# A change to a kernel

A Trainium2 kernel in raw Bass. Each change is traced through the code before it is run; then its result is given, and at the end why.

## The inputs

From the reference program:

~~~python
D_MODEL = 1024
BATCH = 1
SEQ = 1024
DEPTH = 1
BRANCH_WIDTH = D_MODEL // 2
N_BRANCHES = 4
CHUNK = 64
CONV_WIDTH = 4
NORM_EPS = 1e-6
HGRN_HEADS = 4
HGRN_EXPAND = BRANCH_WIDTH // HGRN_HEADS
HGRN_FDIM = HGRN_HEADS * HGRN_EXPAND
HGRN_VDIM = BRANCH_WIDTH
HGRN_VHEAD = HGRN_VDIM // HGRN_HEADS
SSD_DINNER = BRANCH_WIDTH
SSD_HEADDIM = 64
SSD_HEADS = SSD_DINNER // SSD_HEADDIM
SSD_GROUPS = 2
SSD_HPG = SSD_HEADS // SSD_GROUPS
SSD_STATE = 64
SSD_CONV_DIM = SSD_DINNER + 2 * SSD_GROUPS * SSD_STATE
GLA_HEADS = 4
GLA_KDIM = BRANCH_WIDTH // 2
GLA_VDIM = BRANCH_WIDTH
GLA_HEAD_K = GLA_KDIM // GLA_HEADS
GLA_HEAD_V = GLA_VDIM // GLA_HEADS
GLA_GATE_RANK = 16
GLA_GATE_NORMALIZER = 16.0
LRU_WIDTH = BRANCH_WIDTH
LRU_BLOCKS = 8
LRU_BLOCK = LRU_WIDTH // LRU_BLOCKS
LRU_C = 8.0
D_FF = ((8 * D_MODEL // 3 + 255) // 256) * 256
D_IN = sum(IN_SPLITS)
F32 = jnp.float32
_first_inputs = first_inputs
_narrow_inputs = first_inputs
DEPTH_2 = 2
D_HEAD = 64
GRID_W = 64
def setup_inputs(seed=0):
    out = dict(first_inputs(seed))
    for name, value in second_inputs(seed + 1).items():
        if name != "x":
            out[name + "_2"] = value
    return out
def setup_inputs(seed=0):
    import zlib
    import numpy as np
    out = dict(_drawn_inputs(seed))
    spreads = {}
    factors = {'gla_gate_b': 3.336,
     'lru_ba': 8.0,
     'lru_bx': 5.877,
     'norm_e_2': 3.571,
     'gq_a_2': 8.0,
     'gk_a_2': 8.0,
     'rpb_a_2': 4.7,
     'gq_b_2': 8.0,
     'gk_b_2': 8.0,
     'g_cq_2': 8.0,
     'g_ckv_2': 7.996,
     'gq_c_2': 8.0,
     'gk_c_2': 8.0,
     'gq_d_2': 21.64,
     'lam_q1_2': 16.159,
     'lam_k1_2': 34.712,
     'lam_k2_2': 42.564,
     'gk_d_2': 8.0,
     'g_sub_d_2': 8.0}
    for name, (base, spread) in spreads.items():
        noise = np.random.default_rng([zlib.crc32(name.encode()), seed]).standard_normal(out[name].shape)
        drawn = base * np.exp(spread * noise) if base else spread * noise
        out[name] = __import__('jax').numpy.asarray(drawn.astype(out[name].dtype))
    for name, factor in factors.items():
        out[name] = (out[name] * factor).astype(out[name].dtype)
    return out
~~~

## The kernel

This version passes the check below. Parts that the changes do not touch are left out, as marked.

~~~python
from contextlib import ExitStack
import itertools
import math
import numpy as np
import concourse.bass as bass
from concourse import mybir
F32 = mybir.dt.float32
F32R = mybir.dt.float32r
I32 = mybir.dt.int32
ALU = mybir.AluOpType
ACT = mybir.ActivationFunctionType
AX = mybir.AxisListType
P = 128
D = 1024
L = 1024
KD = D // P
NT = L // P
EPS = 1e-6
HQ, HF, HI, HG = 0, 512, 1024, 1536
SZ, SX, SDT = 2048, 2560, 3328
GQ, GK, GV, GG, GLR = 3336, 3592, 3848, 4360, 4872
LX, LG, MG = 4888, 5400, 5912
# ... lines 23 to 48 left out
def build(nc, a):
    with ExitStack() as ctx:
# ... lines 51 to 57 left out
        XH = sb("XH", [P, KD, L], F32R)
        ACC = nc.alloc_sbuf_tensor_at("ACC", [P, KD, L], F32, offset=xh_at)
        XL = nc.alloc_sbuf_tensor_at("XL", [P, KD, L], F32R, offset=h_at)
# ... lines 61 to 64 left out
        WR = sb("WR", [P, 4, 8, P])
        WH = sb("WH", [P, 4, 8, P], F32R)
        WL = nc.alloc_sbuf_tensor_at("WL", [P, 4, 8, P], F32R, offset=w_at)
# ... lines 68 to 71 left out
        PS = [ctx.enter_context(nc.psum_tensor(f"ps{i}", [P, L], F32)) for i in range(4)]
# ... lines 73 to 75 left out
        s_dve_step = sem("dve_step")
# ... lines 77 to 85 left out
        s_wsplit = sem("wsplit")
# ... lines 87 to 102 left out
        s_ys = sem("ys")
# ... lines 104 to 120 left out
        gate_out = [sem("gate_out_even"), sem("gate_out_odd")]
# ... lines 122 to 152 left out
        filled = [ctx.enter_context(nc.semaphore(f"filled{i}")) for i in range(4)]
        freed = [ctx.enter_context(nc.semaphore(f"freed{i}")) for i in range(4)]
        w_in = [ctx.enter_context(nc.semaphore(f"w_in{i}")) for i in range(4)]
        def A(i):
            return AR[:, i, :]
# ... lines 158 to 177 left out
        splits = []
        nw = [0]
        nsplit = [0]
        def bank(name):
            return J[name] % 4
        def turn(name):
            return J[name] // 4 + 1
        GU = {}
# ... lines 186 to 188 left out
        KREADY = []
        GROUPS = [(0, 8), (8, 8), (16, 6)]
        RS = [A(23)[:, 544 + 16 * j:560 + 16 * j] for j in range(4)]
        CQ, CK = [8, 9, 4, 5], [10, 11, 6, 7]
# ... lines 193 to 200 stand in the diff
        def weave(main, side):
            main, side = iter(main), iter(side)
            for _ in main:
                next(side, None)
# ... lines 205 to 215 left out
        win, wbr, wout, wfi, wfo = a["w_in"][0], a["w_branch"][0], a["w_out"][0], a["w_ffn_in"][0], a["w_ffn_out"][0]
        wie, woe, wio, woo = a["w_in_e_2"][0], a["w_out_e_2"][0], a["w_in_o_2"][0], a["w_out_o_2"][0]
        wcq, wckv = a["w_cq_b_2"][0], a["w_ckv_b_2"][0]
        def cols(w, c0, m=P, k0=0, nk=8):
            return w[k0 * P:(k0 + nk) * P, c0:c0 + m].rearrange("(k p) c -> p k c", p=P)
        @block.tensor
        def _(pe):
            def opn(name):
                n = njobs[0]
                njobs[0] += 1
                assert name not in J, name
                J[name] = n
                return PS[n % 4], n
            def weight(src, n, m=P, kp=P, nk=8, dup=False):
                w = nw[0]
                nw[0] += 1
                loads.append((src, n, m, kp, nk, dup))
                return w
            def gemm(name, src, rhs, m=P, kp=P, nk=8, dup=False):
                pt, n = opn(name)
                pe.wait_ge(freed[n % 4], n // 4)
                w = weight(src, n, m, kp, nk, dup)
# ... lines 238 to 243 left out
            def two_after_norm(jobs, norm):
# ... lines 245 to 253 left out
                pe.wait_ge(s_wsplit, nsplit[0])
# ... lines 255 to 263 left out
                for k in range(KD):
                    pe.wait_ge(s_xlo[k % 2], t * (KD // 2) + k // 2 + 1)
                    for pt, n, slot in places:
                        for h in range(2):
                            mm = pe.matmul(pt[:, h * 512:h * 512 + 512], WH[:, slot, k, :],
                                           XL[:, k, h * 512:h * 512 + 512], start=False, stop=k == KD - 1,
# ... lines 270 to 272 left out
            def three(pt, slot, m):
                for h in range(2):
                    passes = [(k, WH, XH) for k in range(KD)] + [(k, WL, XH) for k in range(KD)] \
                        + [(k, WH, XL) for k in range(KD)]
                    for i, (k, wp, xp) in enumerate(passes):
                        mm = pe.matmul(pt[0:m, h * 512:h * 512 + 512], wp[:, slot, k, 0:m],
                                       xp[:, k, h * 512:h * 512 + 512], start=i == 0, stop=i == 3 * KD - 1)
                return mm
            def split_gemm(name, src, nk, hi, lo, ready=None):
                pt, n = opn(name)
                pe.wait_ge(freed[n % 4], n // 4)
                w = weight(src, n, P, P, nk)
                splits.append(("weight", w, P, nk))
                nsplit[0] += 1
                pe.wait_ge(s_wsplit, nsplit[0])
                passes = [(k, WH, hi) for k in range(nk)] + [(k, WL, hi) for k in range(nk)] \
                    + [(k, WH, lo) for k in range(nk)]
                for h in range(2):
                    for i, (k, wp, xp) in enumerate(passes):
                        if ready is not None and h == 0:
                            ready(i, k)
                        mm = pe.matmul(pt[:, h * 512:h * 512 + 512], wp[:, w % 4, k, :],
                                       xp(k)[:, h * 512:h * 512 + 512], start=i == 0, stop=i == 3 * nk - 1)
                mm.then_inc(filled[n % 4], 1)
            gates_done = [0]
            def mg():
                g = gates_done[0]
                gates_done[0] += 1
                xgemm(("mg", g), cols(win, MG + g * P))
            def xgemm(name, src, m=P, dup=False):
                pt, n = opn(name)
                pe.wait_ge(freed[n % 4], n // 4)
                w = weight(src, n, m, P, 8, dup)
                splits.append(("weight", w, m, 8))
# ... lines 307 to 312 stand in the diff
                for t in range(NT):
                    mm = pe.transpose(pt[:, t * P:t * P + P], src[:, t * P:t * P + P], IDENT)
                mm.then_inc(filled[n % 4], 1)
            def sums(name, kind, srcs, m=P):
                pt, n = opn(name)
                pe.wait_ge(freed[n % 4], n // 4)
                kinds = (kind,) * len(srcs) if isinstance(kind, str) else kind
                for i in range(4):
                    for j, s in enumerate(srcs):
# ... lines 322 to 329 left out
            def spread(name, roots, heads=1):
                spreads[0] += 1
                pe.wait_ge(s_newton, spreads[0])
                pt, n = opn(name)
# ... lines 334 to 386 left out
            banks = []
# ... lines 388 to 419 left out
            def gla_q(u):
                xgemm(("q", u), cols(win, HQ + u * P if u < 4 else GQ + (u - 4) * P))
            def gla_k(u):
                xgemm(("k", u), cols(win, HF + u * P if u < 4 else GK + (u - 4) * P))
# ... lines 424 to 459 left out
            gla_k(0)
            for u in range(6):
                nh = 1 if u < 4 else 2
                if u == 4:
                    xgemm(("glr",), cols(win, GLR, 16), m=16)
                    spread(("onb", 3, 0), A(22))
                if u < 4:
                    vc, gc = [HI + u * P], [HG + u * P]
                else:
# ... lines 469 to 471 left out
                    vc = [GV + (2 * w + hh) * P for hh in range(2)]
                    gc = [GG + (2 * w + hh) * P for hh in range(2)]
                dk = P // nh
                pe.wait_ge(freed[bank(("q", u))], turn(("q", u)))
                pe.wait_ge(freed[bank(("k", u))], turn(("k", u)))
                for l in range(-1, NLEV):
                    if l == 0 and u < 4:
                        mg()
                    if l >= 0:
# ... lines 481 to 504 stand in the diff
                        elif kind == "v":
                            xgemm(("v", u, hh), cols(win, vc[hh]))
                        else:
                            pe.wait_ge(freed[bank(("v", u, hh))], turn(("v", u, hh)))
                            transposes(("vt", u, hh), A(24))
# ... lines 510 to 516 stand in the diff
                    xgemm(("lx", 0), cols(win, LX))
                pe.wait_ge(freed[bank(("kdt", u))], turn(("kdt", u)))
                vtok = [A(25), A(13)]
                for hh in range(nh):
                    pe.wait_ge(freed[bank(("vt", u, hh))], turn(("vt", u, hh)))
                pt, n = opn(("U", u))
                pe.wait_ge(freed[n % 4], n // 4)
                for t in range(NT - 1):
                    for hh in range(nh):
                        c = slice(t * P, t * P + P)
# ... lines 527 to 534 stand in the diff
                    am = [A(23), A(12)][hh]
                    r = slice(hh * dk, hh * dk + dk)
                    if hh == 1:
                        spread(("onb", u, 0), A(22))
                    pt, n = opn(("o", u, hh))
                    pe.wait_ge(freed[n % 4], n // 4)
                    for t in range(NT):
                        c = slice(t * P, t * P + P)
                        mm = pe.matmul(pt[:, c], vtok[hh][:, c], am[:, c], start=True, stop=t == 0)
# ... lines 544 to 558 stand in the diff
            for f in range(4):
                if f < 3:
                    xgemm(("lx", f + 1), cols(win, LX + (f + 1) * P))
                if f == 0:
                    spread(("onb", 5, 1), A(22))
                    mg()
                pe.wait_ge(s_conv, 6 + f + 1)
                pe.wait_ge(s_bd_in, 64)
                for i, nm in enumerate(("lr", "li")):
                    pt, n = opn((nm, f))
# ... lines 569 to 573 left out
                if f < 3:
                    xgemm(("lg", f + 1), cols(win, LG + (f + 1) * P))
            def run(iters, jobs, first=None, ready={}):
# ... lines 577 to 581 left out
                for k, (ws, _) in enumerate(jobs):
                    for src, nk in ws:
                        body.append((src, n0 + k, nk))
                loads.append(("run", iters, nj, body))
                ns0 = nsplit[0]
                per = sum(rhs is None for _, rhs in jobs)
                if per:
                    splits.extend(("weight", w0 + i * nwt + at, P, 8) for i in range(iters)
                                  for at, (_, rhs) in enumerate(jobs) if rhs is None)
                nsplit[0] += per * iters
                njobs[0] += nj * iters
                nw[0] += nwt * iters
                with pe.Fori(0, iters) as i:
                    w, ns = w0, ns0
                    for k, (ws, rhs) in enumerate(jobs):
# ... lines 597 to 599 left out
                        if rhs is None:
                            ns += 1
                            pe.wait_ge(s_wsplit, i * per + ns)
# ... lines 603 to 608 left out
                        for src, nk in ws:
                            if k in ready:
                                pe.wait_ge(s_ys, ready[k])
# ... lines 612 to 738 left out
            def prep_c(h):
                p = h // 2
                if h % 2:
                    pe.wait_ge(freed[bank(("vc", p))], turn(("vc", p)))
# ... lines 743 to 754 left out
                if h % 2 == 0:
                    src = wckv.rearrange("k (h c) -> k h c", c=128)[:, 2 * p:2 * p + 2, 64:128]
# ... lines 757 to 775 left out
            def attend_windows(ready):
                nu = 32
                base = cnt["unit"]
                for s in range(nu + LAG + 1):
# ... lines 780 to 802 left out
                    if LAG + 1 <= s < nu + LAG + 1:
# ... lines 804 to 809 left out
                        for rr in range(2):
                            r = 2 * u + rr
                            r0 = min(max(r - 4, 0), 8)
                            vt = (A(12 + p % 2) if r0 % 2 == 0 else A(18 + p % 2))
# ... lines 814 to 983 left out
        def _(sp):
# ... lines 985 to 990 left out
            def load(w, src, m, kp, nk, dup):
                dst = WR[:, w % 4]
                if len(src.shape) == 2:
                    dst = dst[0:kp, 0, 0:m]
                elif src.shape[1] == 2 and src.shape[2] == 64:
                    dst = dst[:, 0, :].rearrange("p (h c) -> p h c", h=2)
                elif dup:
                    dst = dst.rearrange("p k (two c) -> p k two c", two=2)[:, 0:nk, 0, :]
                    sp.dma_start(dst, src).then_inc(s_half_in, 16)
                    dst = WR[:, w % 4].rearrange("p k (two c) -> p k two c", two=2)[:, 0:nk, 1, :]
                    sp.wait_ge(s_half_in, 16 * (dups[0] + 1))
                    dups[0] += 1
                else:
                    dst = dst[:, 0:nk, 0:m]
                sp.dma_start(dst, src).then_inc(w_in[w % 4], 16)
            dups = [0]
            w = 0
            for e in loads:
                if e[0] == "run":
                    _, iters, nj, body = e
                    nb = len(body)
                    def issue(i, kk, prev):
                        src, _, nk = body[kk]
                        wm, c0, ii, step, k0 = src(i)
# ... lines 1015 to 1034 left out
                elif e[0] == "gate":
                    g = e[1]
                    if g == 0:
                        sp.wait_ge(s_ys, 16)
                    sp.wait_ge(gate_out[g % 2], 16 * (g // 2 + 1))
# ... lines 1040 to 1043 left out
                else:
                    src, n, m, kp, nk, dup = e
# ... lines 1046 to 1052 left out
        def _(act):
            done = {}
            def tick(sem):
                done[sem.name] = done.get(sem.name, 0) + 1
                return done[sem.name]
# ... lines 1058 to 1063 left out
            def other(function):
                table[0] = ""
                return function
            def seeds(name, x, eps=epsc):
                logs()
                act.wait_ge(filled[bank(name)], turn(name))
                act.activation(x[:, 0:P], PS[bank(name)][:, 0:P], ACT.Ln, bias=eps).then_inc(s_act_step, 1)
                act.wait_ge(s_act_step, tick(s_act_step))
                act.activation(x[:, 0:P], x[:, 0:P], ACT.Exp, scale=-0.5).then_inc(s_seed, 1)
                act.wait_ge(s_seed, tick(s_seed))
# ... lines 1074 to 1087 left out
            def rms(i):
                seeds(("norm", i), A(25), eps2c if i == 3 else epsc)
                for k in range(KD):
                    act.wait_ge(s_normed, norm_turn(i) * KD + k + 1)
                    act.activation(XH[:, k, :], A(8 + k), ACT.Copy).then_inc(s_xhi, 1)
# ... lines 1093 to 1114 left out
            def ssd_silu(k):
                act.wait_ge(s_conv, k + 1)
                act.activation(A(8 + k), A(8 + k), other(ACT.Silu)).then_inc(s_ssd_silu, 1)
# ... lines 1118 to 1139 left out
            act.activation(A(1)[0:8, :], A(1)[0:8, :], other(ACT.Ln), bias=1.0).then_inc(s_dt_ln, 1)
# ... lines 1141 to 1160 left out
            def gate_store(slot):
                g = gates_at[0]
                gates_at[0] += 1
                act.wait_ge(filled[bank(("mg", g))], turn(("mg", g)))
                if g >= 1:
                    act.wait_ge(gate_out[(g - 1) % 2], 16 * ((g - 1) // 2 + 1))
                act.activation(A(slot), PS[bank(("mg", g))][:, :], other(ACT.Sigmoid)).then_inc(freed[bank(("mg", g))], 1)
                act.wait_ge(freed[bank(("mg", g))], turn(("mg", g)))
                act.dma_start(a["gates"][g], A(slot)).then_inc(gate_out[g % 2], 16)
            def gate_landed():
                g = gates_at[0] - 1
                act.wait_ge(gate_out[g % 2], 16 * (g // 2 + 1))
# ... lines 1173 to 1181 left out
            for fz in range(4):
# ... lines 1183 to 1185 left out
                if fz == 2:
                    act.wait_ge(s_ys, 2)
# ... lines 1188 to 1200 left out
            def lru_x(k):
# ... lines 1202 to 1204 left out
                act.activation(A(LX_RAW[k % 2]), PS[bank(("lx", k))][:, :], ACT.Copy)\
                    .then_inc(freed[bank(("lx", k))], 1)
                act.wait_ge(freed[bank(("lx", k))], turn(("lx", k)))
            def lru_gate(k):
                if k >= 2:
                    act.wait_ge(s_ys, 12 + k - 1)
                act.wait_ge(filled[bank(("lg", k))], turn(("lg", k)))
                act.activation(A(LX_GATE[k % 2]), PS[bank(("lg", k))][:, :], other(ACT.Gelu_apprx_tanh))\
                    .then_inc(freed[bank(("lg", k))], 1)
                act.wait_ge(freed[bank(("lg", k))], turn(("lg", k)))
            def block_diagonal():
                act.wait_ge(s_bd_zero, 1)
                bd = A(20).rearrange("p (i f c) -> p i f c", i=2, c=P)
                for i, w in enumerate((a["lru_wa"][0], a["lru_wx"][0])):
# ... lines 1219 to 1221 left out
            def gla_q(u):
                act.wait_ge(filled[bank(("q", u))], turn(("q", u)))
                act.activation(A(16), PS[bank(("q", u))][:, :], other(ACT.Silu) if u < 4 else ACT.Copy,
                               scale=1.0 if u < 4 else 0.125).then_inc(freed[bank(("q", u))], 1)
                act.wait_ge(freed[bank(("q", u))], turn(("q", u)))
            def gla_k(u):
                act.wait_ge(filled[bank(("k", u))], turn(("k", u)))
                t = PS[bank(("k", u))]
                if u < 4:
                    act.activation(A(17), t[:, :], other(ACT.Sigmoid), scale=-1.0).then_inc(s_act_step, 1)
                    act.wait_ge(s_act_step, tick(s_act_step))
                    act.activation(A(18), t[:, :], ACT.Copy)\
                        .then_inc(freed[bank(("k", u))], 1)
                else:
# ... lines 1236 to 1241 stand in the diff
            for u in range(6):
                nh = 1 if u < 4 else 2
                if u == 4:
                    act.wait_ge(filled[bank(("glr",))], turn(("glr",)))
                    act.activation(A(11)[0:16, :], PS[bank(("glr",))][0:16, :], ACT.Copy)\
# ... lines 1247 to 1258 left out
                act.activation(A(19), A(19), other(ACT.Ln), bias=1.0).then_inc(s_lnr, 1)
                act.wait_ge(s_lnr, tick(s_lnr))
                if 1 <= u < 4:
                    gate_store(9)
                for l in range(NLEV):
                    act.wait_ge(s_expo, u * NLEV + l + 1)
                    act.activation(A(XLEV[l % 3]), A(XLEV[l % 3]), ACT.Exp).then_inc(s_expd, 1)
# ... lines 1266 to 1293 stand in the diff
                    act.wait_ge(filled[bank(("o", u, hh))], turn(("o", u, hh)))
                    t = PS[bank(("o", u, hh))]
                    act.activation(A(24), t[:, :], ACT.Copy).then_inc(s_act_step, 1)
# ... lines 1297 to 1300 left out
                    if u < 4 or u == 4 and hh:
                        gla_q(u + 1)
                    elif hh:
# ... lines 1304 to 1312 stand in the diff
                    lru_x(k + 1)
                if k == 0:
                    gate_store(27)
                act.wait_ge(s_ys, 12 + k)
                act.wait_ge(filled[bank(("lr", k))], turn(("lr", k)))
                act.activation(A(18), PS[bank(("lr", k))][:, :], other(ACT.Sigmoid), bias=par("ba", k))\
# ... lines 1319 to 1321 left out
                act.activation(A(19), PS[bank(("li", k))][:, :], other(ACT.Sigmoid), bias=par("bx", k))\
# ... lines 1323 to 1325 left out
                act.activation(A(21), A(18), other(ACT.Tanh), scale=SM[:, 8 + k:9 + k]).then_inc(s_lru_q, 1)
# ... lines 1327 to 1330 left out
                act.activation(A(21), A(21), other(ACT.Sqrt), scale=2.0).then_inc(s_lru_q, 1)
# ... lines 1332 to 1334 left out
            while gates_at[0] < 32:
                gate_store(27 + gates_at[0] % 2)
            reload()
            for b in range(4):
                for k in range(4):
                    act.wait_ge(s_ys, 16)
# ... lines 1341 to 1343 left out
                    act.activation(R(16 + 4 * (b % 2) + k), A(4 * b + k), ACT.Copy).then_inc(s_yhi, 1)
                    act.wait_ge(s_yhi, tick(s_yhi))
            for i in range(KD):
                act.wait_ge(s_acc, 2 * KD + i + 1)
                act.activation(R(i), ACC[:, i, :], ACT.Copy).then_inc(s_mhi, 1)
# ... lines 1349 to 1352 left out
            def hidden_high(t, k):
                nu = J[("ffn_in", t // 8)] + 2 * k + 1
                act.wait_ge(freed[nu % 4], nu // 4 + 1)
                act.activation(R(k), A(26 + t % 2), ACT.Copy).then_inc(s_hidhi, 1)
                act.wait_ge(s_hidhi, tick(s_hidhi))
            for g, (t0, nt) in enumerate(GROUPS):
                for k in range(nt):
# ... lines 1360 to 1363 left out
                    act.activation(A(24 + k % 2), PS[ng % 4][:, :], other(ACT.Silu)).then_inc(freed[ng % 4], 1)
# ... lines 1365 to 1373 left out
            act.activation(A(24), PS[bank(("norm_fb",))][:, :], ACT.Copy).then_inc(freed[bank(("norm_fb",))], 1)
# ... lines 1375 to 1378 left out
            def rotated(dst, src, starts, half, landed=s_rot_in[0]):
                for r in starts:
                    act.dma_start(dst[r:r + half, :], src[r + half:r + 2 * half, :]).then_inc(landed, 16)
                    act.dma_start(dst[r + half:r + 2 * half, :], src[r:r + half, :]).then_inc(landed, 16)
            def raw(name, dst, sq, m=P, gain=1.0, turned=None):
                act.wait_ge(filled[bank(name)], turn(name))
                t = PS[bank(name)]
                act.activation(dst[0:m, :], t[0:m, :], ACT.Copy, scale=gain).then_inc(s_act_step, 1)
                act.wait_ge(s_act_step, tick(s_act_step))
                if turned is not None:
                    tmp, starts, half, landed = turned
# ... lines 1390 to 1411 left out
            def to_sbuf(name):
                act.wait_ge(filled[bank(name)], turn(name))
                act.activation(A(27), PS[bank(name)][:, :], ACT.Copy).then_inc(freed[bank(name)], 1)
                act.wait_ge(freed[bank(name)], turn(name))
            def to_tokens(name, dst):
                act.wait_ge(filled[bank(name)], turn(name))
                act.activation(dst, PS[bank(name)][:, :], ACT.Copy).then_inc(freed[bank(name)], 1)
# ... lines 1419 to 1450 left out
            def gate(name, dst):
                act.wait_ge(filled[bank(name)], turn(name))
                act.activation(dst, PS[bank(name)][:, :], other(ACT.Silu)).then_inc(freed[bank(name)], 1)
                act.wait_ge(freed[bank(name)], turn(name))
                logs()
            def prep_bkv():
# ... lines 1457 to 1463 left out
                for dst, src in ((A(11)[0:64], A(10)[64:128]), (A(11)[64:128], A(10)[64:128]),
                                 (A(10)[64:128], A(10)[0:64])):
                    act.activation(dst, src, ACT.Copy).then_inc(s_kdup, 1)
# ... lines 1467 to 1477 left out
            def prep_c0():
                tables(1)
                for j in range(2):
                    act.wait_ge(filled[bank(("cq", j))], turn(("cq", j)))
                    t = PS[bank(("cq", j))]
                    act.activation(A(18 + j), t[:, :], ACT.Copy).then_inc(s_act_step, 1)
# ... lines 1484 to 1497 left out
                act.activation(A(21)[64:96, :], A(21)[64:96, :], ACT.Copy, scale=PAR[64:96, c:c + 1]).then_inc(s_act_step, 1)
# ... lines 1499 to 1502 left out
                act.activation(A(9)[96:128, :], A(21)[64:96, :], ACT.Copy).then_inc(s_act_step, 1)
                act.wait_ge(s_act_step, tick(s_act_step))
                yield
            def prep_c(h):
# ... lines 1507 to 1521 left out
                act.activation(kt[0:64, :], t[0:64, :], ACT.Copy, scale=par("gkc", 0, 64)).then_inc(s_act_step, 1)
# ... lines 1523 to 1526 left out
                act.activation(kt[64:96, :], A(9)[96:128, :], ACT.Copy).then_inc(s_act_step, 1)
# ... lines 1528 to 1642 left out
            def high(k, last):
                act.wait_ge(freed[bank(last)], turn(last))
                act.activation(XH[:, k, :], A(k), ACT.Copy).then_inc(s_ehi, 1)
# ... lines 1646 to 1683 left out
            act.wait_ge(s_out_in, 16 * NT)
        @block.vector
        def _(v):
            done = {}
            def tick(sem):
                done[sem.name] = done.get(sem.name, 0) + 1
                return done[sem.name]
# ... lines 1691 to 1723 left out
            def norm(i, w):
# ... lines 1725 to 1732 left out
                for k in range(1, KD, 2):
                    v.wait_ge(s_xhi, t * KD + k + 1)
                    TT(XL[:, k, :], A(8 + k), XH[:, k, :], ALU.subtract).then_inc(s_xlo[1], 1)
# ... lines 1736 to 1751 left out
            def conv(src, dst, w, nf, fi, b):
                TS(dst, src, par(w, 3 * nf + fi), par(b, fi), ALU.mult, ALU.add).then_inc(s_dve_step, 1)
                v.wait_ge(s_dve_step, tick(s_dve_step))
                for s in (1, 2, 3):
                    STT(dst[:, s:L], src[:, 0:L - s], par(w, (3 - s) * nf + fi), dst[:, s:L], ALU.mult, ALU.add).then_inc((s_conv if s == 3 else s_dve_step), 1)
# ... lines 1757 to 1792 left out
            for k in range(4):
                v.wait_ge(filled[bank(("xt", k))], turn(("xt", k)))
                t = PS[bank(("xt", k))]
                for hh in range(2):
                    h = 2 * k + hh
                    o = xdt[:, :, h * 64:h * 64 + 64]
                    step = TT(o, tt(t[:, :])[:, :, hh * 64:hh * 64 + 64],
                          th(0)[:, :, h, :].to_broadcast([P, NT, 64]), ALU.mult)
                    if hh:
                        step.then_inc(freed[bank(("xt", k))], 1)
                        v.wait_ge(freed[bank(("xt", k))], turn(("xt", k)))
                    else:
                        step.then_inc(s_dve_step, 1)
                        v.wait_ge(s_dve_step, tick(s_dve_step))
                for hh in range(2):
                    h = 2 * k + hh
                    TT(xdd[:, :, h * 64:h * 64 + 64], xdt[:, :, h * 64:h * 64 + 64],
                          th(256)[:, :, h, :].to_broadcast([P, NT, 64]), ALU.mult).then_inc((s_xdt if hh else s_dve_step), 1)
# ... lines 1811 to 1849 left out
            for k in range(4):
# ... lines 1851 to 1859 left out
                if k % 2:
# ... lines 1861 to 1865 left out
                    for j in (k - 1, k):
                        STT(A(4 + j), A(8 + j), par("snw", j), rb[:, :], ALU.mult, ALU.mult).then_inc(s_ys, 1)
                        v.wait_ge(s_ys, tick(s_ys))
# ... lines 1869 to 1898 left out
            for u in range(6):
                nh = 1 if u < 4 else 2
# ... lines 1901 to 1906 left out
                if nh == 2:
                    TS(A(18), A(18), 1.0 / 16.0).then_inc(s_dve_step, 1)
                    v.wait_ge(s_dve_step, tick(s_dve_step))
                for t in range(NT):
# ... lines 1911 to 1917 left out
                def expo(l):
                    s = 64 >> l
                    nb = L // (2 * s)
                    x, b = halves(A(XLEV[l % 3]), l), halves(A(20), l)
                    mid = b[:, :, 0, s - 1:s].to_broadcast([P, nb, s])
                    TT(x[:, :, 0, :], mid, b[:, :, 0, :], ALU.subtract).then_inc(s_dve_step, 1)
                    v.wait_ge(s_dve_step, tick(s_dve_step))
                    TT(x[:, :, 1, :], b[:, :, 1, :], mid, ALU.subtract).then_inc(s_expo, 1)
                    v.wait_ge(s_expo, tick(s_expo))
                def pred(l):
# ... lines 1928 to 1935 stand in the diff
                            s = 64 >> l
                            nb = P // (2 * s)
                            step = v.copy_predicated(
# ... lines 1939 to 1947 stand in the diff
                    if l >= 1:
                        pred(l - 2)
                    if l < NLEV - 1:
# ... lines 1951 to 1959 left out
                TT(tt(A(15)), b[:, :, P - 1:P].to_broadcast([P, NT, P]), b, ALU.subtract).then_inc(s_qdec, 1)
# ... lines 1961 to 1975 left out
                for c in range(1, NT - 1):
                    el = A(18)[:, c * P + P - 1:c * P + P]
                    STT(s[:, (c + 1) * P:(c + 2) * P], s[:, c * P:c * P + P], el, t[:, c * P:c * P + P],
                           ALU.mult, ALU.add).then_inc((s_g_state if c == NT - 2 else s_dve_step), 1)
                    v.wait_ge((s_g_state if c == NT - 2 else s_dve_step), tick((s_g_state if c == NT - 2 else s_dve_step)))
# ... lines 1981 to 1983 left out
                for hh in range(nh):
                    newton(("on", u, hh), A(22))
                    ob = ("onb", u, hh)
                    STT(A(24), A(24), par("hnw" if u < 4 else "gnw"), spread(ob)[:, :], ALU.mult, ALU.mult)\
                        .then_inc(freed[bank(ob)], 1)
# ... lines 1989 to 1995 stand in the diff
                v.wait_ge(freed[bank(("lx", k))], turn(("lx", k)))
                conv(A(LX_RAW[k % 2]), A(LXC[k % 2]), "lcw", 4, k, "lcb")
            lru_conv(0)
            for k in range(4):
# ... lines 2000 to 2015 left out
                TT(A(12 + k), A(22), A(LX_GATE[k % 2]), ALU.mult).then_inc(s_ys, 1)
                v.wait_ge(s_ys, tick(s_ys))
# ... lines 2018 to 2022 left out
            def lower_merged(i):
                v.wait_ge(s_mhi, i + 1)
                TT(XH[:, i, :], ACC[:, i, :], R(i), ALU.subtract).then_inc(s_mlo, 1)
# ... lines 2026 to 2028 left out
            v.wait_ge(gate_out[1], 16 * 16)
# ... lines 2030 to 2188 left out
            def attend(kind, nu, scale, odst, gate, nv, o0):
                base = cnt["unit"]
                nm = 2 if kind == "D" else 1
                for s in range(nu + LAG + 1 + (4 if kind == "D" else 0)):
                    if s < nu:
# ... lines 2194 to 2196 left out
                        for m in range(nm):
                            v.wait_ge(filled[bank(("S", b, m))], turn(("S", b, m)))
                            t = PS[bank(("S", b, m))]
                            if kind == "A":
# ... lines 2201 to 2203 left out
                                for rr in range(2):
                                    r = 2 * (b % 8) + rr
                                    off = min(max(r - 4, 0), 8) - r + 7
                                    step = STT(A(16 + b % 2)[:, rr * 512:rr * 512 + 512], t[:, rr * 512:rr * 512 + 512],
                                           0.125, A((4 if rr else 25) + p % 2)[:, off * 64:off * 64 + 512], ALU.mult, ALU.add)
                                    if rr:
                                        step.then_inc(freed[bank(("S", b, 0))], 1)
                                        v.wait_ge(freed[bank(("S", b, 0))], turn(("S", b, 0)))
                                    else:
                                        step.then_inc(s_dve_step, 1)
# ... lines 2214 to 2332 left out
            def low(k):
                v.wait_ge(s_ehi, tick_of["ehi"] + 1)
                tick_of["ehi"] += 1
                TT(R(k), A(k), XH[:, k, :], ALU.subtract).then_inc(s_elo, 1)
# ... lines 2337 to 2365 left out
        def _(pool):
            done = {}
            def tick(sem):
                done[sem.name] = done.get(sem.name, 0) + 1
                return done[sem.name]
            for e in splits:
                if e[0] == "weight":
# ... lines 2373 to 2377 left out
                    pool.tensor_tensor(lo, full, hi, ALU.subtract).then_inc(s_wsplit, 1)
                    pool.wait_ge(s_wsplit, tick(s_wsplit))
# ... lines 2380 to 2428 left out
        for d0, half, ang in starts:
# ... lines 2430 to 2509 left out
~~~

## The check

Each version is built for the chip and then run in the instruction-level simulator with its race detector on. The run must end, and the outputs must be finite and agree with the reference within bounds. A version can fail by a data race, a semaphore race, a deadlock, NaN or inf, wrong values, a read of memory that it has not written, or a refusal by the build. The simulator fills memory that was never written with NaN and refuses most reads of bytes that still belong to an earlier tile.

## Change 1, to the kernel above

~~~diff
--- before.py
+++ after.py
@@ -193,8 +193,9 @@
         PROB = {"B": [A(i) for i in (16, 17, 18, 19)], "C": [A(16), A(17), A(24), MSKF]}
         XLEV = [21, 22, 28]
         LX_RAW, LXC, LX_GATE = [17, 24], [23, 25], [16, 26]
-        FILL = {1: {0: [("g", 0)], 2: [("v", 0)], 4: [("vt", 0)]},
-                2: {-1: [("g", 0)], 0: [("g", 1)], 1: [("v", 0)], 2: [("vt", 0), ("v", 1)], 4: [("vt", 1)]}}
+        FILL = {1: {4: [("vt", 0)]}, 2: {}}
+        LATE = {1: {3: [("g", 0)], 4: [("v", 0)], 6: [("vt", 0)]},
+                2: {1: [("g", 0)], 3: [("g", 1)], 4: [("v", 0)], 5: [("vt", 0)], 6: [("v", 1)]}}
         def norm_turn(i):
             return i - (i > 2)
         block = ctx.enter_context(nc.Block())
@@ -307,6 +308,26 @@
                 nsplit[0] += 1
                 pe.wait_ge(s_wsplit, nsplit[0])
                 three(pt, w % 4, m).then_inc(filled[n % 4], 1)
+            def xhalves(name, src):
+                pt, n = opn(name)
+                pe.wait_ge(freed[n % 4], n // 4)
+                w = weight(src, n)
+                splits.append(("weight", w, P, 8))
+                nsplit[0] += 1
+                pe.wait_ge(s_wsplit, nsplit[0])
+                for h in range(2):
+                    passes = [(k, WH, XH) for k in range(KD)] + [(k, WL, XH) for k in range(KD)] \
+                        + [(k, WH, XL) for k in range(KD)]
+                    for i, (k, wp, xp) in enumerate(passes):
+                        mm = pe.matmul(pt[:, h * 512:h * 512 + 512], wp[:, w % 4, k, :],
+                                       xp[:, k, h * 512:h * 512 + 512], start=i == 0, stop=i == 3 * KD - 1)
+                    if h:
+                        mm.then_inc(filled[n % 4], 1)
+                    yield
+            def mg_halves():
+                g = gates_done[0]
+                gates_done[0] += 1
+                return xhalves(("mg", g), cols(win, MG + g * P))
             def transposes(name, src, p=P, m=P):
                 pt, n = opn(name)
                 pe.wait_ge(freed[n % 4], n // 4)
@@ -481,24 +502,51 @@
                         pe.wait_ge(s_xlev, u * NLEV + l + 1)
                     x1, x2 = (A(17), A(16)) if l < 0 else (A(XLEV[l % 3]),) * 2
                     banks = []
-                    for hh in range(nh):
+                    for hh in range(nh if l < 0 else 1):
                         pt, n = opn(("P", u, l, hh))
                         pe.wait_ge(freed[n % 4], n // 4)
                         banks.append((pt, n))
                     for t in range(NT):
                         c = slice(t * P, t * P + P)
-                        for hh, (pt, n) in enumerate(banks):
+                        for hh in range(nh):
                             r = slice(hh * dk, hh * dk + dk)
                             if l < 0:
+                                pt, n = banks[hh]
                                 mm = pe.matmul(pt[:, c], x1[r, c], x2[r, c], start=True, stop=True)
                             else:
                                 later = x2[r, c].rearrange("p (b h s) -> p b h s", h=2, s=64 >> l)[:, :, 1, :]
-                                out = pt[:, t * 64:t * 64 + 64].rearrange("p (b s) -> p b s", s=64 >> l)
+                                o = hh * 512 + t * 64
+                                out = pt[:, o:o + 64].rearrange("p (b s) -> p b s", s=64 >> l)
                                 mm = pe.matmul(out, x1[r, c], later, start=True, stop=True)
-                            if t == NT - 1:
+                            if t == NT - 1 and (l < 0 or hh == nh - 1):
                                 mm.then_inc(filled[n % 4], 1)
                     if u == 5 and l < 0:
                         spread(("onb", 4, 1), A(22))
+                    if u >= 4:
+                        if l < 0:
+                            xgemm(("g", u, 0), cols(win, gc[0]))
+                            mg()
+                        elif l == 0:
+                            half = xhalves(("g", u, 1), cols(win, gc[1]))
+                        elif l == 2:
+                            half = xhalves(("v", u, 0), cols(win, vc[0]))
+                        elif l == 4:
+                            pe.wait_ge(freed[bank(("v", u, 0))], turn(("v", u, 0)))
+                            transposes(("vt", u, 0), A(24))
+                            half = xhalves(("v", u, 1), cols(win, vc[1]))
+                        elif l == 6:
+                            pe.wait_ge(freed[bank(("v", u, 1))], turn(("v", u, 1)))
+                            transposes(("vt", u, 1), A(24))
+                            GU[u] = gates_done[0]
+                            half = mg_halves()
+                        if l >= 0:
+                            next(half)
+                    if u < 4 and l >= 0:
+                        if l in (0, 2, 5):
+                            half = xhalves(("g", u, 0), cols(win, gc[0])) if l == 0 else \
+                                xhalves(("v", u, 0), cols(win, vc[0])) if l == 2 else mg_halves()
+                        if l != 4:
+                            next(half)
                     for kind, hh in FILL[nh].get(l, ()):
                         if kind == "g":
                             xgemm(("g", u, hh), cols(win, gc[hh]))
@@ -510,7 +558,8 @@
                 pe.wait_ge(s_kdec, u + 1)
                 transposes(("kdt", u), A(15))
                 if u < 4:
-                    gla_q(u + 1)
+                    half = xhalves(("q", u + 1), cols(win, HQ + (u + 1) * P if u < 3 else GQ))
+                    next(half)
                 elif u == 4:
                     gla_k(u + 1)
                 else:
@@ -527,8 +576,7 @@
                         mm = pe.matmul(pt[hh * dk:hh * dk + dk, c], A(27)[:, t * P + hh * dk:t * P + hh * dk + dk],
                                        vtok[hh][:, c], start=True, stop=True)
                 mm.then_inc(filled[n % 4], 1)
-                if u < 4:
-                    gla_k(u + 1)
+                next(half)
                 pe.wait_ge(s_a_done, u + 1)
                 pe.wait_ge(s_g_state, u + 1)
                 for hh in range(nh):
@@ -544,15 +592,19 @@
                         if t:
                             mm = pe.matmul(pt[:, c], A(19)[r, c], A(16)[r, c], start=False, stop=True)
                     mm.then_inc(filled[n % 4], 1)
-                    if u == 4 and hh:
+                    if u < 4:
+                        gla_k(u + 1)
+                    elif hh == 0:
+                        half = mg_halves()
+                        next(half)
+                    elif u == 4:
                         gla_q(u + 1)
-                    elif hh:
+                    else:
                         xgemm(("lg", 0), cols(win, LG))
-                    if hh == nh - 1:
-                        GU[u] = gates_done[0]
-                        mg()
                     pe.wait_ge(freed[bank(("o", u, hh))], turn(("o", u, hh)))
                     sums(("on", u, hh), "w128", [A(21)])
+                    if u >= 4 and hh == 0:
+                        next(half)
                 if u < 3:
                     mg()
                     spread(("onb", u, 0), A(22))
@@ -1236,6 +1288,14 @@
                     act.activation(A(17), t[:, :], ACT.Copy)\
                         .then_inc(freed[bank(("k", u))], 1)
                 act.wait_ge(freed[bank(("k", u))], turn(("k", u)))
+            def leave(kind, u, hh):
+                name = (kind, u, hh)
+                act.wait_ge(s_ys, 4 + u if u < 4 else 8 + 2 * (u - 4))
+                act.wait_ge(filled[bank(name)], turn(name))
+                dst = {"g": [A(26), A(14)], "v": [A(24), A(24)], "vt": [A(25), A(13)]}[kind][hh]
+                act.activation(dst, PS[bank(name)][:, :], other(ACT.Silu) if kind == "g" else ACT.Copy)\
+                    .then_inc(freed[bank(name)], 1)
+                act.wait_ge(freed[bank(name)], turn(name))
             act.wait_ge(s_ys, 4)
             gla_q(0)
             gla_k(0)
@@ -1266,28 +1326,30 @@
                     act.wait_ge(s_expd, tick(s_expd))
                     if l == 1 and u < 4:
                         gate_store(10)
-                    for kind, hh in FILL[nh].get(l - 2, ()):
-                        name = (kind, u, hh)
-                        act.wait_ge(s_ys, 4 + u if u < 4 else 8 + 2 * (u - 4))
-                        act.wait_ge(filled[bank(name)], turn(name))
-                        dst = {"g": [A(26), A(14)], "v": [A(24), A(24)], "vt": [A(25), A(13)]}[kind][hh]
-                        act.activation(dst, PS[bank(name)][:, :], other(ACT.Silu) if kind == "g" else ACT.Copy)\
-                            .then_inc(freed[bank(name)], 1)
-                        act.wait_ge(freed[bank(name)], turn(name))
+                    for kind, hh in LATE[nh].get(l, ()):
+                        leave(kind, u, hh)
+                    if l == 1 and u >= 4:
+                        gate_store(10)
                 act.wait_ge(s_qdec, u + 1)
                 act.activation(A(15), A(15), ACT.Exp).then_inc(s_dec_exp, 1)
                 act.wait_ge(s_dec_exp, tick(s_dec_exp))
                 act.activation(A(18), A(20), ACT.Exp).then_inc(s_dec_exp, 1)
                 act.wait_ge(s_dec_exp, tick(s_dec_exp))
+                if u >= 4:
+                    leave("vt", u, 1)
                 act.wait_ge(filled[bank(("kdt", u))], turn(("kdt", u)))
                 act.activation(A(27), PS[bank(("kdt", u))][:, :], ACT.Copy)\
                     .then_inc(freed[bank(("kdt", u))], 1)
                 act.wait_ge(freed[bank(("kdt", u))], turn(("kdt", u)))
-                if u == 4:
+                if u < 4:
+                    gate_store(10)
+                elif u == 4:
                     gla_k(u + 1)
                 elif u == 5:
                     lru_x(0)
                     block_diagonal()
+                if u >= 4:
+                    gate_store(10)
                 for hh in range(nh):
                     if hh:
                         act.wait_ge(s_ys, 8 + 2 * (u - 4) + 1)
@@ -1304,9 +1366,9 @@
                         lru_gate(0)
                     if u < 4:
                         gla_k(u + 1)
-                    if hh == nh - 1:
+                    seeds(("on", u, hh), A(22))
+                    if u >= 4 and hh == 0:
                         gate_store(10 if u < 5 else 27)
-                    seeds(("on", u, hh), A(22))
             act.wait_ge(s_ys, 12)
             for k in range(4):
                 if k < 3:
@@ -1928,8 +1990,9 @@
                     m = MSK[:, l % (NLEV + 1):l % (NLEV + 1) + 1, :]
                     for hh in range(nh):
                         am = [A(23), A(12)][hh]
-                        v.wait_ge(filled[bank(("P", u, l, hh))], turn(("P", u, l, hh)))
-                        x = PS[bank(("P", u, l, hh))]
+                        name = ("P", u, l, hh if l < 0 else 0)
+                        v.wait_ge(filled[bank(name)], turn(name))
+                        x = PS[bank(name)]
                         if l < 0:
                             step = v.copy_predicated(tt(am), m.to_broadcast([P, NT, P]), tt(x[:, :]))
                         else:
@@ -1939,9 +2002,13 @@
                                 am.rearrange("p (t b h s) -> p t b h s", b=nb, h=2, s=s)[:, :, :, 1, :],
                                 m.rearrange("p o (b h s) -> p o b h s", h=2, s=s)[:, :, :, 1, :]
                                 .to_broadcast([P, NT, nb, s]),
-                                x[:, 0:512].rearrange("p (t b s) -> p t b s", b=nb, s=s))
-                        step.then_inc(freed[bank(("P", u, l, hh))], 1)
-                        v.wait_ge(freed[bank(("P", u, l, hh))], turn(("P", u, l, hh)))
+                                x[:, hh * 512:hh * 512 + 512].rearrange("p (t b s) -> p t b s", b=nb, s=s))
+                        if l < 0 or hh == nh - 1:
+                            step.then_inc(freed[bank(name)], 1)
+                            v.wait_ge(freed[bank(name)], turn(name))
+                        else:
+                            step.then_inc(s_dve_step, 1)
+                            v.wait_ge(s_dve_step, tick(s_dve_step))
                 expo(0)
                 v.wait_ge(freed[bank(("q", u))], turn(("q", u)))
                 for l in range(NLEV):
@@ -1989,7 +2056,7 @@
                     v.wait_ge(freed[bank(ob)], turn(ob))
                     dst = A(u) if u < 4 else A(8 + 2 * (u - 4) + hh)
                     if u == 5 and hh == 0:
-                        v.wait_ge(gate_out[GU[4] % 2], 16 * (GU[4] // 2 + 1))
+                        v.wait_ge(gate_out[GU[5] % 2], 16 * (GU[5] // 2 + 1))
                     TT(dst, A(24), [A(26), A(14)][hh], ALU.mult).then_inc(s_ys, 1)
                     v.wait_ge(s_ys, tick(s_ys))
             def lru_conv(k):
~~~

### Trace

1. The diff in order.
 - `FILL` shrinks, and `LATE` gives ACT's drain levels.
 - `xhalves`/`mg_halves` are PE generators that fill one PS tile in two 512-column parts, with `filled` incremented on the second.
 - Level products for l >= 0 use one job, with hh at columns `hh * 512`.
 - For u >= 4, jobs g, v, vt and gates are placed by level; for u < 4, g, v and the l = 5 gate become halves.
 - After `kdt`: q in halves, `next(half)` after U, and gla_k after o.
 - ACT: `leave`, `LATE`, moved `gate_store` calls.
 - DVE: `pred` reads the shared tile, and the A(10) guard uses `GU[5]`.

2. Does every generator get exactly two `next` calls? With s = 64 >> l down to 1, l runs 0..6.
 - u < 4: g at 0,1; v at 2,3; none at 4; mg at 5,6; q before and after U.
 - u >= 4: g1 at 0,1; v0 at 2,3; v1 at 4,5; mg at 6 and after U; a second mg around `sums`.
 - Both parts yield, so no StopIteration arises. `opn` and `weight` run inside the first `next`, so job, load and split numbers follow PE issue order.

3. Does a half left open let a tile be reused? The longest span is the l = 6 gate at u >= 4. Jobs kdt, gla_k (or lx) and U come between, three jobs, then the second part, then o. o is four jobs later and waits for `freed` of that gate. Increments of one `filled[b]` stay in order.

4. Ring at u < 4, relative numbers: P-1 0, mg 1, P0 2, g 3, P1 4, P2 5, v 6, P3 7, P4 8, vt 9, P5 10, mg 11, P6 12, kdt 13, q 14, U 15, o 16, k 17, on 18.
 - P1 needs job 0: `pred(-1)` at DVE l = 1.
 - P2 needs job 1: `gate_store(10)` at ACT l = 1.
 - P3 needs g: ACT drains it at l = 3, and PE completed it at l = 1.
 - vt needs P2 (`pred(2)` at DVE l = 4) and v drained at ACT l = 4, which PE filled at l = 3.
 - P5 needs v. P6 needs P4, `pred(4)` at DVE l = 6, ahead of the same trip's level product.
 - kdt needs vt, drained at l = 6. q needs P5, U needs mg 11 (stored after kdt), o needs P6, and on needs q. ACT takes o, then q, then k, then `seeds`, and PE issued k before waiting on o. No cycle.

5. Ring at u = 4: P-1 0 and 1, g0 2, mg 3, P0 4, g1 5, P1 6, P2 7, v0 8, P3 9, P4 10, vt0 11, v1 12, P5 13, P6 14, vt1 15, mg 16, kdt 17, k 18, U 19, o0 20, mg 21, on0 22, onb 23, o1 24, q 25, on1 26.
 - P1 waits for g0 (`LATE` 1), P2 for mg 3 (stored at l = 1), P3 for g1 (`LATE` 3). vt0 waits for P2 and for v0 (`LATE` 4).
 - vt1 waits for v1 (`LATE` 6) and vt0 (`LATE` 5). kdt needs P5, k needs P6.
 - ACT does both decay exps before `leave("vt", u, 1)`, so a DVE step needing `s_dec_exp` does not wait on vt1.
 - o0 needs mg 16: PE finishes it after U, before waiting for o0's tile, and ACT stores it before waiting for o0.
 - q 25 needs mg 21: stored after `seeds` of hh = 0. `next(half)` follows `sums`, so `seeds` has its input first.

6. At u = 5, with gz 27 opened first, the extra `spread(("onb", 4, 1))` comes after both P-1 jobs: 28, 29, onb 30, g0 31, mg 32, P0 33. Job 32 needs 28 freed. Could that close a loop? `pred(-1)` at DVE l = 1 needs only 28 and 29 filled, then `expo(2)` proceeds. ACT does exp 1 and g0 before waiting for 32. Later distances repeat step 5, with lx in place of k and lg in place of q. `block_diagonal` precedes the first post-kdt gate, where ACT already waited for `s_bd_zero` before o. The line producing it is left out.

7. The merged level tile: each PS tile is [P, 1024] fp32, two 2 KiB banks. hh = 0 writes columns 0..511 and hh = 1 writes 512..1023. The row tiles 0:64 and 64:128 therefore keep separate banks; the Trainium skill's PSUM page says that different row tiles are not able to access the same PSUM bank at the same time. The single increment sits on the t = 7, hh = 1 matmul. The TensorE page states that matmuls complete in program order, so hh = 0 is covered. `n` comes from the one-trip opening loop.

8. DVE side: both hh wait for name `("P", u, l, 0)`. hh = 0 increments `s_dve_step` and waits; hh = 1 increments `freed` once, matching one job. For l = -1 two names and two frees remain. Slices `x[:, hh * 512:hh * 512 + 512]` match the writes, and copy_predicated still has one PSUM data input.

9. Buffers of the moved drains. v1 enters A(24) at l = 6, after vt0's transposes were awaited as filled at l = 5. vt0 to A(25) and vt1 to A(13) follow the previous o reads, which ACT awaited. A(26) and A(14) are guarded by `s_ys` 8 or 10 in `leave`. At u < 4 the count is 4 + u, the previous unit's last output.

10. Gates. Per u < 4: mg at l = 0, halves at 5, and one at the end for u < 3; ACT stores at l = 1, after kdt, and in slot 9 of the next unit. Per u >= 4: three produced, and three stored in the same order. That makes 17, plus one at f = 0 of the `lx` loop and two (f = 0 and 2) in the earlier `seg` loop, so 20. ACT's `while gates_at[0] < 32` adapts; PE's matching remainder is left out.

11. A(10) at u = 5: stores at l = 1 and after `lru_x(0)` use slot 10, the third uses 27. `GU[5]` is taken before the l = 6 `mg_halves`, so it names the last slot-10 gate. `gate_store` waits for gate g - 1 before writing, so the earlier one has landed too. DVE's wait on `gate_out[GU[5] % 2]` covers the write to A(10). The next increment of that parity is at k = 0, after `s_ys` 12, past this wait. Slot 27 is written after o0 filled, hence after U read A(27).

12. The weight slots: at most one other weight starts while a half is open, so a slot four weights later is not reached. Pool's waits are left out, but their premise is unchanged.

13. Forecast: no fault follows from the printed lines. The riskiest access is DVE's write of A(10) at u = 5 against the gate DMA, closed by the `GU[5]` wait. The tightest dependency is o0 on the half gate, closed by `next(half)` after U and `gate_store(10)` before the hh loop. What remains is the unseen PE gate remainder and Pool waits. The version should pass.

Verdict before the run: it passes the check (chance of passing: 83 in 100).

### Result

The version passed the check. It also gave the right result on a Trainium2 chip.

## Why change 1 passed

A near version deadlocked:

~~~text
DeadlockException: Deadlock detected!
simulate(): machine quiescent with 50 timeline(s) still parked — deadlock:
  core 0 I-18533: parked on SemWait { wait: SyncWait { sync_type: semaphore, id: 192, ant_name: Some("filled2"), wait_mode: sem_ge_imm, wait_value: Some(39), wait_reg: None }, receive_overhead_ns: 0 }
  core 0 I-19792: parked on SemWait { wait: SyncWait { sync_type: semaphore, id: 192, ant_name: Some("filled2"), wait_mode: sem_ge_imm, wait_value: Some(39), wait_reg: None }, receive_overhead_ns: 4 }
[cut]
~~~

From that version to this one:

~~~diff
--- before.py
+++ after.py
@@ -536,11 +536,10 @@
                             half = xhalves(("v", u, 1), cols(win, vc[1]))
                         elif l == 6:
+                            pe.wait_ge(freed[bank(("v", u, 1))], turn(("v", u, 1)))
+                            transposes(("vt", u, 1), A(24))
                             GU[u] = gates_done[0]
                             half = mg_halves()
                         if l >= 0:
                             next(half)
-                        if l == 6:
-                            pe.wait_ge(freed[bank(("v", u, 1))], turn(("v", u, 1)))
-                            transposes(("vt", u, 1), A(24))
                     if u < 4 and l >= 0:
                         if l in (0, 2, 5):
~~~

The tightest place is the gate half-job opened at `l == 6` for `u >= 4`. Its second part, and so its `filled` increment, comes only at `next(half)` after the U matmuls. Every job first waits for the tile used four jobs earlier, by `pe.wait_ge(freed[n % 4], n // 4)`. So no job that PE issues before that `next(half)` may be the fourth after the gate.

Here the order is vt1 15, gate 16, kdt 17, k 18, U 19, o0 20. U needs vt1's tile. The first job to need the gate's tile is o0, issued after the second part.

The near version opened the gate before the vt1 transposes: gate 15, vt1 16, kdt 17, k 18, U 19. U then waits for `freed` of the gate. ACT frees it only after `filled`, and PE gives that increment only after U. This is a cycle through PE's own program order.

The message shows two waits on `filled2` for 39. It names no engine or job; likely one is ACT's `gate_store` waiting for this gate. By `bank` and `turn`, value 39 on tile 2 is job number 4 * 38 + 2 = 154; which job has that number cannot be recounted from the printed lines.

The rule comes from the code: four PS tiles, taken in turn. The simulator and chip passes are those reported for this version; the near version on a chip was not run.

The trace in hindsight. The forecast was right. Step 5 decided it, with step 3: the gate is job 16, U is 19 and waits for 15, and "PE finishes it after U, before waiting for o0's tile". The recount of the jobs agrees, including the three jobs between the gate's first part and o0. Steps 6, 10 and 12 leaned on left-out lines: the source of `s_bd_zero`, PE's remaining gates and Pool's waits. The passes settle those doubts for this version.

To carry over. When a matmul job is split so that its second half comes after other jobs from the same rotating PSUM tiles, count the jobs opened in between: with four tiles, at most three may be opened before the second half is issued.
